# A change to a kernel

A Trainium2 kernel in raw Bass for eight cores. Each change is traced through the code before it is run; then its result is given, and at the end why.

## The inputs

From the reference program:

~~~python
D_MODEL = 1024
BATCH = 1
SEQ = 16384
DEPTH = 1
HEAD_DIM = 64
ATTN_GROUPS = ((128, 1), (512, 4), (2048, 16))
HEADS_PER_GROUP = 4
N_ATTN_HEADS = HEADS_PER_GROUP * len(ATTN_GROUPS)
ATTN_WIDTH = N_ATTN_HEADS * HEAD_DIM
ATTN_OUT_WIDTH = HEADS_PER_GROUP * HEAD_DIM
POOL_WINDOWS = (2, 4, 8, 16)
POOL_GROUP_WIDTH = D_MODEL // 16
POOL_WIDTH = POOL_GROUP_WIDTH * len(POOL_WINDOWS)
N_BRANCHES = 2
IN_WIDTH = 3 * ATTN_WIDTH + POOL_WIDTH + N_BRANCHES * D_MODEL
FFN_HIDDEN = -(-8 * D_MODEL // (3 * 256)) * 256
ROPE_THETA = 10000.0
EPS = 1e-6
NEG_INF = -1e30
kernel_name = "hybrid_dilated_attn_pool_gated_swiglu"
def setup_inputs(seed: int = 0) -> dict:
    key = jax.random.key(seed)
    ks = jax.random.split(key, 13)
    f32 = jnp.float32
    def w(k, shape, fan_in):
        return jax.random.normal(k, shape, f32) * (fan_in ** -0.5)
    def gain(k, n):
        return 1.0 + 0.1 * jax.random.normal(k, (DEPTH, n), f32)
    return {
        "x": jax.random.normal(ks[0], (BATCH, SEQ, D_MODEL), f32),
        "g_pre_mix": gain(ks[1], D_MODEL),
        "w_in": w(ks[2], (DEPTH, D_MODEL, IN_WIDTH), D_MODEL),
        "w_pool_mix": w(ks[3], (DEPTH, len(POOL_WINDOWS), POOL_GROUP_WIDTH, POOL_GROUP_WIDTH), POOL_GROUP_WIDTH),
        "pool_scale": gain(ks[4], POOL_WIDTH),
        "w_proj_attn": w(ks[5], (DEPTH, ATTN_OUT_WIDTH, D_MODEL), ATTN_OUT_WIDTH),
        "w_proj_pool": w(ks[6], (DEPTH, POOL_WIDTH, D_MODEL), POOL_WIDTH),
        "w_out": w(ks[7], (DEPTH, D_MODEL, D_MODEL), D_MODEL),
        "g_post_mix": gain(ks[8], D_MODEL),
        "g_pre_ffn": gain(ks[9], D_MODEL),
        "w_gate_up": w(ks[10], (DEPTH, D_MODEL, 2 * FFN_HIDDEN), D_MODEL),
        "w_down": w(ks[11], (DEPTH, FFN_HIDDEN, D_MODEL), FFN_HIDDEN),
        "g_post_ffn": gain(ks[12], D_MODEL),
    }
~~~

## The kernel

This version passes the check below. Parts that the changes do not touch are left out, as marked.

~~~python
import numpy as np
import concourse.bass as bass
import concourse.mybir as mybir
from concourse.bass_utils import run_bass_kernel_spmd
F32 = mybir.dt.float32
BF16 = mybir.dt.bfloat16
AF = mybir.ActivationFunctionType
ALU = mybir.AluOpType
NCORES = 8
S = 16384
D = 1024
T = S // NCORES
NT = T // 128
HT = 2048
FF = 2816
NJ = FF // 128
EPS = 1e-6
KB = 1024
# ... lines 19 to 24 left out
class Eng:
# ... lines 26 to 32 left out
    def wait(self, *evs):
        for ev in evs:
            if ev is None:
                continue
            if isinstance(ev, (list, tuple)):
                self.wait(*ev)
                continue
            key = id(ev.sem)
            if self.seen.get(key, 0) >= ev.val:
                continue
            self.seen[key] = ev.val
            sem, val = ev.sem, ev.val
            self.meta.append(("wait", id(sem), val))
            self.ops.append(lambda e, sem=sem, val=val: e.wait_ge(sem, val))
    def op(self, fn, waits=(), signal=True):
        self.wait(*waits)
        if signal:
            self.count += 1
            sem, val = self.sem, self.count
            self.meta.append(("inc", id(sem), 1))
            self.ops.append(lambda e, fn=fn, sem=sem: fn(e).then_inc(sem, 1))
            return Ev(sem, val)
        self.ops.append(lambda e, fn=fn: fn(e))
        return None
    def last(self):
        return Ev(self.sem, self.count) if self.count else None
    def dma(self, out, in_, dsem, waits=(), **kw):
        self.wait(*waits)
        dsem.count += 16
        sem = dsem.sem
        self.meta.append(("inc", id(sem), 16))
        self.ops.append(lambda e, out=out, in_=in_, sem=sem, kw=kw: e.dma_start(out=out, in_=in_, **kw).then_inc(sem, 16))
        return Ev(sem, dsem.count)
# ... lines 66 to 69 left out
class Prog:
# ... lines 71 to 76 left out
        self.sp = Eng("sync")
# ... lines 78 to 88 left out
    def dsem(self, name):
        return DSem(self.new_sem(name))
    def sb(self, name, shape, dtype, off):
        esz = 2 if dtype == BF16 else 4
        n = 1
        for s_ in shape[1:]:
            n *= s_
        assert off % 32 == 0, (name, off)
        assert off + n * esz <= ARENA_BYTES, (name, off, n * esz)
        self.nsb += 1
        return self.nc.alloc_sbuf_tensor_at("%s_%d" % (name, self.nsb), list(shape), dtype, offset=ARENA_BASE + off)
    def barrier(self):
        evs = [e.last() for e in self.cengs]
        for e in self.engs:
            e.wait(*evs)
    def check_deadlock(self):
# ... lines 105 to 107 left out
        while progress:
            progress = False
            for e in self.engs:
                while pos[e.name] < len(e.meta):
                    kind, sid, val = e.meta[pos[e.name]]
                    if kind == "wait":
                        if semv.get(sid, 0) >= val:
# ... lines 115 to 118 left out
                    else:
                        semv[sid] = semv.get(sid, 0) + val
# ... lines 121 to 125 left out
    def run(self):
        self.check_deadlock()
        nc = self.nc
        with nc.Block() as block:
# ... lines 130 to 138 left out
            def _(e):
# ... lines 140 to 142 left out
            def _(e):
# ... lines 144 to 146 left out
            def _(e):
# ... lines 148 to 151 left out
ARENA_BASE = 18432
ARENA_BYTES = 229376 - ARENA_BASE
class Ring:
    def __init__(self, items):
        self.items = list(items)
        self.free = [None] * len(self.items)
        self.i = 0
    def get(self):
        k = self.i % len(self.items)
        self.i += 1
        return k, self.items[k], self.free[k]
    def release(self, k, ev):
        self.free[k] = ev
def build_program(taps=(), stop_after=None):
    nc = bass.Bass("TRN2", target_bir_lowering=False)
    def din(name, shape, dt=F32):
        return nc.dram_tensor(name, list(shape), dt, kind="ExternalInput").ap()
    xh = din("xh", [HT, D])
    xo = din("xo", [T, D])
    wq_d = din("wq", [6, 128, 8, 128])
    wk_d = din("wk", [6, 128, 8, 128])
    wv_d = din("wv", [3, 128, 8, 256])
    wu_d = din("wu", [2, 128, 8, 128])
    wg_d = din("wg", [8, 128, 2, 8, 128])
    wmix_d = din("wmix", [4, 64, 64])
    wpa_d = din("wpa", [128, 2, D])
    sel_d = din("sel", [64, 2, 128])
    wpp_d = din("wpp", [128, 2, D])
    wout_d = din("wout", [128, 8, D])
    wgu_d = din("wgu", [NJ, 128, 2, 8, 128])
    wdn_d = din("wdn", [128, NJ, D])
    gpre_d = din("gpre", [128, 8])
    gffn_d = din("gffn", [128, 8])
    gpost_d = din("gpost", [128, D])
    gfin_d = din("gfin", [128, D])
# ... lines 187 to 194 stand in the diff
    out_d = nc.dram_tensor("out", [T, D], F32, kind="ExternalOutput").ap()
    x1s_d = nc.dram_tensor("x1s", [T, D], F32, kind="Internal").ap()
    tap_d = {}
    for name, shape, dt in taps:
        tap_d[name] = nc.dram_tensor("tap_" + name, list(shape), dt, kind="ExternalOutput").ap()
    P = Prog(nc)
    pe, act, dve, pool, sp = P.pe, P.act, P.dve, P.pool, P.sp
    d_tap = P.dsem("d_tap")
    def tap(name, ap):
        if name not in tap_d:
            return
        P.barrier()
        nd = len(tap_d[name].shape)
        idx = tuple(slice(None) for _ in range(nd))
        evt = sp.dma(tap_d[name][idx], ap, d_tap)
        for e_ in P.engs:
            e_.wait(evt)
    def finish():
        P.barrier()
# ... lines 214 to 216 left out
    pscm = nc.psum_tensor("ps", [128, 8, 512], F32)
    ps = pscm.__enter__()
    bank_free = [None] * 8
# ... lines 220 to 225 left out
    ident = P.sb("ident", [128, 128], BF16, take(256))
    rotm = P.sb("rotm", [128, 128], BF16, take(256))
    masks = P.sb("masks", [128, 4, 512], BF16, take(4096))
    gpre = P.sb("gpre", [128, 8], F32, take(32))
# ... lines 230 to 233 left out
    uh = P.sb("uh", [128, 2, 16], F32, take(128))
    ssA = P.sb("ssA", [128, 48], F32, take(192))
    msA = P.sb("msA", [128, 48], F32, take(192))
    rsA = P.sb("rsA", [128, 48], F32, take(192))
    nhalf = P.sb("nhalf", [128, 1], F32, take(64))
    onesf = P.sb("onesf", [128, 64], F32, take(256))
    wmixb = P.sb("wmixb", [128, 2, 128], BF16, take(512))
    assert o <= 6 * KB + 512, o
    o = 7 * KB
    R_HT = take(32 * KB)
    R_K = take(35328)
    R_Q = take(24 * KB)
    R_V = take(69 * 4 * 66 * 2)
    R_W = take(24 * KB)
    R_WS = take(8 * KB)
    R_ST = take(17 * KB)
# ... lines 250 to 256 stand in the diff
          P.sb("kT2", [128, 2, 4096], BF16, R_K + 8704 + 10240)]
    KOFF = [1920, 1536, 0]
    qT = P.sb("qT", [128, 6, 2048], BF16, R_Q)
    vA = P.sb("vA", [128, 69, 4, 66], BF16, R_V)
    d_c = P.dsem("d_const")
    act.dma(gpre[:, :], gpre_d[:, :], d_c)
    act.dma(gffn[:, :], gffn_d[:, :], d_c)
    act.dma(pscale[:, :], pscale_d[:, :], d_c)
    act.dma(invw[:, :], invw_d[:, :], d_c)
    ev_const = act.dma(invc[:, :, :], invc_d[:, :, :], d_c)
    ev_ms1 = dve.op(lambda e: e.memset(nhalf[:, :], -0.5))
    ev_ms2 = dve.op(lambda e: e.memset(onesf[:, :], 1.0))
    ev_ms3 = dve.op(lambda e: e.memset(vA[:, 48:69, :, 64:66], 1.0))
    ev_ms4 = dve.op(lambda e: e.memset(wmixb[:, :, :], 0.0))
    pool.wait(ev_ms1)
    dve.wait(ev_const)
# ... lines 273 to 316 stand in the diff
        if rstd_mode["act"]:
            e1 = act.op(lambda e: e.activation(out=msA[:, col:col + 1], in_=ssA[:, col:col + 1], func=AF.Sqrt, scale=1.0 / D, bias=EPS), waits=[ev_ss])
            return dve.op(lambda e: e.reciprocal(out=rsA[:, col:col + 1], in_=msA[:, col:col + 1]), waits=[e1])
        e1 = pool.op(lambda e: e.tensor_scalar(out=msA[:, col:col + 1], in0=ssA[:, col:col + 1], scalar1=1.0 / D, scalar2=EPS,
# ... lines 321 to 331 stand in the diff
        jl = junks if jl is None else jl
        st = junk_st if st is None else st
        k = st["i"] % 2
        st["i"] += 1
        ev = act.op(lambda e: e.activation(out=jl[k][:, :], in_=in_ap, func=AF.Square, accum_out=ssA[:, col:col + 1]),
# ... lines 337 to 405 stand in the diff
        pe.wait(fr, bank_free[bank], *extra_waits)
        ev = None
        for k in range(8):
            ev = pe.op(lambda e, k=k: e.matmul(ps[:, bank, 0:n], lhsT=wfn(k), rhs=rhsfn(k), start=(k == 0), stop=(k == 7)),
# ... lines 410 to 495 stand in the diff
        pe.wait(fr, bank_free[bank], *extra_waits)
        ev = None
        for k in range(8):
            ev = pe.op(lambda e, k=k: e.matmul(ps[:, bank, 0:256], lhsT=tok_ap_fn(k), rhs=wv_tile[:, g, k, :], start=(k == 0), stop=(k == 7)),
                       signal=(k == 7))
        src = ps[:, bank, 0:256].rearrange("p (h d) -> p h d", h=4)
        vflip[0] += 1
        if evac == "act" or (evac is None and vflip[0] % 2):
            ev2 = act.op(lambda e: e.activation(out=vA[:, blk, :, 0:64], in_=src, func=AF.Copy), waits=[ev])
        else:
            ev2 = dve.op(lambda e: e.tensor_copy(out=vA[:, blk, :, 0:64], in_=src), waits=[ev])
        pj_ring.release(k_, ev2)
        bank_free[bank] = ev2
        return ev2
    def blk_idx(g, s_, m):
        if g == 0:
            return 48 if m == 0 else m - 1
# ... lines 513 to 591 stand in the diff
        ev_uhc.append(dve.op(lambda e, c=c: e.tensor_copy(out=X[:, c, 0:16], in_=uh[:, c, :])))
        for b in range(4):
            k_, bank, ev = proj_fm(lambda k, c=c: wu_t[c][:, k, :], lambda k, b=b: hT[:, k, b * 512:(b + 1) * 512], 512)
            ev2 = act.op(lambda e, c=c, b=b, bank=bank: e.activation(out=X[:, c, 16 + b * 512:16 + (b + 1) * 512], in_=ps[:, bank, 0:512], func=AF.Copy),
                         waits=[ev])
            pj_ring.release(k_, ev2)
            bank_free[bank] = ev2
    ev_X = act.last()
# ... lines 600 to 603 left out
    L = 2064
    pev = [ev_X] + ev_uhc
    engs2 = [dve, pool]
    for c in range(2):
        eng = engs2[c]
        e1 = eng.op(lambda e, c=c: e.tensor_tensor(out=Y[:, 1:L], in0=X[:, c, 1:L], in1=X[:, c, 0:L - 1], op=ALU.add), waits=pev)
        if c == 0:
            e2 = eng.op(lambda e: e.tensor_tensor(out=Z[64:128, 3:L], in0=Y[64:128, 3:L], in1=Y[64:128, 1:L - 2], op=ALU.add), waits=[e1])
            fin = [(0, 64, Y), (64, 128, Z)]
            elast = e2
        else:
            e2 = eng.op(lambda e: e.tensor_tensor(out=Z[:, 3:L], in0=Y[:, 3:L], in1=Y[:, 1:L - 2], op=ALU.add), waits=[e1])
            e3 = eng.op(lambda e: e.tensor_tensor(out=Y[:, 7:L], in0=Z[:, 7:L], in1=Z[:, 3:L - 4], op=ALU.add), waits=[e2])
            e4 = eng.op(lambda e: e.tensor_tensor(out=Z[64:128, 15:L], in0=Y[64:128, 15:L], in1=Y[64:128, 7:L - 8], op=ALU.add), waits=[e3])
# ... lines 618 to 631 left out
        v_block(wvr, 0, lambda k, n=n: hT[:, k, n * 128:(n + 1) * 128], blk_idx(0, 0, 1 + n), evac="act")
    for rho in range(4):
        for n1 in range(4):
            v_block(wvr, 1, lambda k, rho=rho, n1=n1: hT[:, k, 512 * n1 + rho:512 * (n1 + 1):4], blk_idx(1, rho, 1 + n1), evac="act")
    for r in range(16):
        v_block(wvr, 2, lambda k, r=r: hT[:, k, r:2048:16], blk_idx(2, r, 1), evac="act")
    ev_z = pev
    for c in range(2):
# ... lines 640 to 646 stand in the diff
            bank_free[bank] = ev2
    P.barrier()
    acc = P.sb("acc", [128, 4, 2048], F32, R_W)
    PTc = [P.sb("PTc%d" % i, [128, 512], BF16, R_ST + i * KB) for i in range(3)]
    PTp = [P.sb("PTp%d" % i, [128, 512], BF16, R_ST + 4 * KB + i * KB) for i in range(3)]
    pt_free = [None, None, None]
    s_ring = Ring([(0, 1), (2, 3), (4, 5)])
    o_ring = Ring([6, 7])
# ... lines 655 to 663 left out
    def kcols(g, s_, slot, prev):
# ... lines 665 to 672 left out
        m = 0 if prev else 1
        return slice(r * 256 + 128 * m, r * 256 + 128 * (m + 1)), blk_idx(2, r, m)
    def acc_dst(g, s_, h):
        if g == 0:
            return acc[0:65, h, s_ * 512:(s_ + 1) * 512], None
        if g == 1:
            return acc[0:65, h, s_:2048:4], None
        a3 = acc[0:65, h, :].rearrange("p (a r) -> p r a", r=16)[:, 4 * s_:4 * s_ + 4, :]
# ... lines 681 to 687 stand in the diff
        pe.wait(frO, bank_free[bankO], ev_mc, ev_mp)
        ev = None
        for slot in range(4):
            _, bp = kcols(g, s_, slot, True)
            _, bc = kcols(g, s_, slot, False)
            pe.op(lambda e, slot=slot, bp=bp: e.matmul(ps[0:65, bankO, slot * 128:(slot + 1) * 128], lhsT=vA[:, bp, h, 0:65],
                                                       rhs=PTp[ub][:, slot * 128:(slot + 1) * 128], start=True, stop=False), signal=False)
            ev = pe.op(lambda e, slot=slot, bc=bc: e.matmul(ps[0:65, bankO, slot * 128:(slot + 1) * 128], lhsT=vA[:, bc, h, 0:65],
                                                            rhs=PTc[ub][:, slot * 128:(slot + 1) * 128], start=False, stop=True), signal=(slot == 3))
        pt_free[ub] = ev
        dst, rr = acc_dst(g, s_, h)
        src = ps[0:65, bankO, :]
        if rr is not None:
            src = src.rearrange(rr, r=4)
        if g == 0:
            ev2 = act.op(lambda e: e.activation(out=dst, in_=src, func=AF.Copy), waits=[ev])
            acc_g0_ev[0] = ev2
        else:
            ev2 = dve.op(lambda e: e.tensor_tensor(out=dst, in0=src, in1=dst, op=ALU.add), waits=[ev, acc_g0_ev[0]])
        o_ring.release(ko, ev2)
        bank_free[bankO] = ev2
        return ev2
    att_u = 0
    for g in range(3):
        for s_ in range(4):
            for h in range(4):
                ub = att_u % 3
                att_u += 1
                pr, hf = h // 2, h % 2
                p0 = 64 * hf
                ks, (bC, bP), frS = s_ring.get()
                pe.wait(frS, bank_free[bC], bank_free[bP])
                evs = None
                for slot in range(4):
                    qs = qcols(g, s_, slot)
                    kc, _ = kcols(g, s_, slot, False)
                    kp, _ = kcols(g, s_, slot, True)
# ... lines 725 to 728 left out
                ev_ec = act.op(lambda e, ub=ub, bC=bC: e.activation(out=PTc[ub][:, :], in_=ps[:, bC, :], func=AF.Exp, scale=0.125),
                               waits=[evs, pt_free[ub]])
# ... lines 731 to 735 left out
                ev_mc = dve.op(lambda e, ub=ub: e.tensor_tensor(out=PTc[ub][:, :], in0=PTc[ub][:, :], in1=masks[:, MC, :], op=ALU.mult), waits=[ev_ec])
                ev_mp = dve.op(lambda e, ub=ub, mp=mp: e.tensor_tensor(out=PTp[ub][:, :], in0=PTp[ub][:, :], in1=masks[:, mp, :], op=ALU.mult), waits=[ev_ep])
# ... lines 738 to 742 left out
    P.barrier()
# ... lines 744 to 758 left out
    d_wm2 = P.dsem("d_wm2")
# ... lines 760 to 762 left out
    d_wg = [P.dsem("d_wg%d" % i) for i in range(2)]
# ... lines 764 to 777 left out
    def norm_rows(h):
        hb = h % 2
        ev_ln = act.op(lambda e: e.activation(out=lnrow1[64:65, :], in_=acc[64:65, h, :], func=AF.Ln), waits=[ex_prev[0]])
        ev_ex = act.op(lambda e: e.activation(out=rrow[h][64:65, :], in_=lnrow1[64:65, :], func=AF.Exp, scale=-1.0), waits=[ev_ln])
# ... lines 782 to 786 left out
    def norm_apply(h):
# ... lines 788 to 790 left out
        for b in range(4):
            k_, bank, fr = pj_ring.get()
            pe.op(lambda e, b=b, bank=bank: e.matmul(ps[0:64, bank, 0:512], lhsT=onesb[64:65, 0:64], rhs=hirow[hb][64:65, b * 512:(b + 1) * 512],
                                                     start=True, stop=False), waits=[fr, bank_free[bank], ev_hi, ev_lo, ev_ob], signal=False)
            ev = pe.op(lambda e, b=b, bank=bank: e.matmul(ps[0:64, bank, 0:512], lhsT=onesb[64:65, 0:64], rhs=lorow[hb][64:65, b * 512:(b + 1) * 512],
                                                          start=False, stop=True))
            ev2 = dve.op(lambda e, b=b, bank=bank: e.tensor_tensor(out=oT[0:64, h, b * 512:(b + 1) * 512], in0=ps[0:64, bank, 0:512],
                                                                   in1=acc[0:64, h, b * 512:(b + 1) * 512], op=ALU.mult), waits=[ev])
# ... lines 799 to 888 left out
    xin = [P.sb("xin%d" % i, [128, D], F32, R_ST + i * 4 * KB) for i in range(4)]
# ... lines 890 to 911 left out
        ev = None
        for hf in range(2):
# ... lines 914 to 917 left out
    def norm_part(pr_, ev_mm, col, gvec, ev_g, b):
        yap = pair_ap(pr_)
        ev_sq = sq_accum(yap, col, [ev_mm], junks2, junk_st2)
        ev_rs = rstd_chain(ev_sq, col)
        ev_t = dve.op(lambda e: e.scalar_tensor_tensor(out=tb[b][:, :], in0=yap, scalar=rsA[:, col:col + 1], in1=gvec[:, :], op0=ALU.mult, op1=ALU.mult),
# ... lines 923 to 925 left out
        ev_o = pool.op(lambda e: e.tensor_tensor(out=outbuf[:, :], in0=tb[b][:, :], in1=xres[:, :], op=ALU.add), waits=[ev_t, ev_xres, out_free])
# ... lines 927 to 930 left out
        ev_o = add_part(ev_t, xres, ev_xres, outbuf, out_free, b)
# ... lines 932 to 934 left out
        col = ss_col[0] % 48
# ... lines 936 to 938 left out
        bank_free[pr_[0]] = ev_t
        bank_free[pr_[1]] = ev_t
# ... lines 941 to 943 left out
        xb = i % 3
        ev_o = add_part(ev_t, xin[b], ev_x, x1b[xb], x1b_free[xb], i % 3)
# ... lines 946 to 950 left out
        (i, b, ev_o, ev_st) = st
        col2 = ss_col[0] % 48
        ss_col[0] += 1
        ev_sq = sq_accum(x1b[b][:, :], col2, [ev_o], junks2, junk_st2)
        ev_rs = rstd_chain(ev_sq, col2)
        return (i, b, ev_st, col2, ev_rs)
    def wout_stage2b2(st):
        (i, b, ev_st, col2, ev_rs) = st
        b2 = i % 2
        ev_xs = act.op(lambda e: e.activation(out=xs2[b2][:, :], in_=x1b[b][:, :], func=AF.Copy, scale=rsA[:, col2:col2 + 1]), waits=[ev_rs, xs2_free[b2]])
        x1b_free[b] = [ev_xs, ev_st]
        k_, bank, fr = tr_ring2.get()
        psb = ps[:, bank, :].bitcast(BF16).rearrange("p (k t) -> p k t", k=8)
        pe.wait(ev_xs, fr, bank_free[bank])
        ev_tr = None
# ... lines 966 to 968 left out
        ev_ev = dve.op(lambda e: e.tensor_tensor(out=hT[:, :, i * 128:(i + 1) * 128], in0=psb, in1=gffn[:, :].unsqueeze(2).to_broadcast([128, 8, 128]), op=ALU.mult),
                       waits=[ev_tr])
        tr_ring2.release(k_, ev_ev)
        bank_free[bank] = ev_ev
    wgu_boot = [P.sb("wgub%d" % i, [128, 2, 8, 128], BF16, R_Q + i * 4 * KB) for i in range(2)]
    d_gub = [P.dsem("d_gub%d" % i) for i in range(2)]
    boot_ev = [pool.dma(wgu_boot[i][:, :, :, :], wgu_d[i], d_gub[i]) for i in range(2)]
    d_wd = P.dsem("d_wd")
    ev_gf = sp.dma(gfin[:, :], gfin_d[:, :], P.dsem("d_gfin"))
# ... lines 978 to 989 left out
    P.barrier()
# ... lines 991 to 996 left out
    d_gu = [P.dsem("d_gu%d" % i) for i in range(3)]
    gu_free = [None, None, None]
    sa_free = [None, None]
    d_x1i = [P.dsem("d_x1i%d" % i) for i in range(2)]
    d_out = [P.dsem("d_out%d" % i) for i in range(2)]
# ... lines 1002 to 1011 left out
    def issue_gu(idx):
        hf, j = loads[idx]
        b = idx % 3
        ld_ev[idx] = pool.dma(wgu[b][:, :, :, :], wgu_d[j], d_gu[b], waits=[gu_free[b]])
# ... lines 1016 to 1018 left out
    for hf in range(2):
        for j in range(NJ):
# ... lines 1021 to 1027 left out
            for b in range(2):
# ... lines 1029 to 1032 left out
                pe.wait(fra, bank_free[ba], bank_free[bb], ld_ev[idx])
                for k in range(8):
                    e1 = pe.op(lambda e, k=k, wbuf=wbuf, ba=ba, tok=tok: e.matmul(ps[:, ba, :], lhsT=wbuf[:, 0, k, :], rhs=hT[:, k, tok], start=(k == 0), stop=(k == 7)),
                               signal=(k == 7))
                for k in range(8):
                    e2 = pe.op(lambda e, k=k, wbuf=wbuf, bb=bb, tok=tok: e.matmul(ps[:, bb, :], lhsT=wbuf[:, 1, k, :], rhs=hT[:, k, tok], start=(k == 0), stop=(k == 7)),
                               signal=(k == 7))
                if b == 1:
                    gu_free[wb] = e2
                es = act.op(lambda e, ub=ub, ba=ba: e.activation(out=sa[ub][:, :], in_=ps[:, ba, :], func=AF.Silu), waits=[e1, sa_free[ub]])
# ... lines 1043 to 1049 left out
        for il in range(8):
            i = hf * 8 + il
            b = i % 2
            ev_x1 = sp.dma(xin[b][:, :], x1s_d[i * 128:(i + 1) * 128, :], d_x1i[b], waits=[xin_free[b], x1_store_ev[i]])
            kp, pr_, frp = pair_ring2.get()
            pe.wait(frp, bank_free[pr_[0]], bank_free[pr_[1]], ev_wd, ev_ff)
            ev = None
            for h2 in range(2):
                for j in range(NJ):
                    ev = pe.op(lambda e, j=j, h2=h2, pr_=pr_, il=il: e.matmul(ps[:, pr_[0] + h2, :], lhsT=ffT[:, j, il * 128:(il + 1) * 128],
                                                                               rhs=wdn[:, j, h2 * 512:(h2 + 1) * 512], start=(j == 0), stop=(j == NJ - 1)),
                               signal=(j == NJ - 1 and h2 == 1))
            col = ss_col[0] % 48
            ss_col[0] += 1
            ev_t, ev_o = norm_res(pr_, ev, col, gfin, ev_gf, xin[b], ev_x1, obuf[b], obuf_free[b], b)
# ... lines 1065 to 1068 left out
            ev_out = sp.dma(out_d[i * 128:(i + 1) * 128, :], obuf[b][:, :], d_out[b], waits=[ev_o])
            obuf_free[b] = ev_out
            out_evs.append(ev_out)
        dve.wait(pe.last())
    sp.wait(out_evs[-1], out_evs[-2])
    for e_ in P.cengs:
        e_.wait(out_evs[-1], out_evs[-2])
    P.run()
    pscm.__exit__(None, None, None)
    return nc
def _rope_tables():
    half = 32
    inv_freq = 10000.0 ** (-(np.arange(half, dtype=np.float64) * 2.0 / 64.0))
    pos = np.arange(-HT, S, dtype=np.float64)
    ang = pos[:, None] * inv_freq[None, :]
    cos = np.cos(ang).astype(np.float32)
    sin = np.sin(ang).astype(np.float32)
# ... lines 1086 to 1094 stand in the diff
    f = np.float32
    x = np.asarray(x, f).reshape(S, D)
    w_in = np.asarray(w_in, f)[0]
    def chunks(wcols, n):
        nc_ = wcols.shape[1] // n
        return np.ascontiguousarray(wcols.reshape(8, 128, nc_, n).transpose(2, 1, 0, 3))
    wq = chunks(w_in[:, 0:768], 128)
    wk = chunks(w_in[:, 768:1536], 128)
    wv = chunks(w_in[:, 1536:2304], 256)
    wu = chunks(w_in[:, 2304:2560], 128)
# ... lines 1105 to 1107 left out
    wmix = np.ascontiguousarray(np.asarray(w_pool_mix, f)[0])
# ... lines 1109 to 1121 left out
    gpre = fm(g_pre_mix[0])
# ... lines 1123 to 1129 left out
    C, Sn = _rope_tables()
    ident = np.eye(128, dtype=f)
    rotm = np.zeros((128, 128), f)
# ... lines 1133 to 1139 left out
    common = dict(wq=wq, wk=wk, wv=wv, wu=wu, wg=wg, wmix=wmix, wpa=wpa, sel=sel, wpp=wpp, wout=wout, wgu=wgu, wdn=wdn,
                  gpre=gpre, gffn=gffn, gpost=gpost, gfin=gfin, pscale=pscale, invw=invw, ident=ident, rotm=rotm)
    in_maps = []
    for c in range(NCORES):
        mH = mP if c > 0 else np.zeros_like(mP)
        masks = np.zeros((128, 4, 512), f)
        masks[:, 0] = np.tile(mC, (1, 4))
        masks[:, 1] = np.tile(mP, (1, 4))
        masks[:, 2] = np.tile(mH, (1, 4))
        masks[:, 3] = np.concatenate([mH, mP, mP, mP], axis=1)
        xo = x[c * T:(c + 1) * T]
        xh_ = x[c * T - HT:c * T] if c > 0 else np.zeros((HT, D), f)
        tpos = np.arange(16, dtype=f) + c * T
        cnt = np.minimum(tpos[None, :] + 1.0, wpart[:, None])
# ... lines 1154 to 1160 stand in the diff
           g_post_mix, g_pre_ffn, w_gate_up, w_down, g_post_ffn):
    in_maps = _host_inputs(x, g_pre_mix, w_in, w_pool_mix, pool_scale, w_proj_attn, w_proj_pool, w_out,
                           g_post_mix, g_pre_ffn, w_gate_up, w_down, g_post_ffn)
    nc = build_program()
    res = run_bass_kernel_spmd(nc, in_maps, core_ids=list(range(NCORES)))
    out = np.concatenate([np.asarray(r["out"], np.float32) for r in res.results], axis=0)
    return out.reshape(1, S, D)
~~~

## The check

Each version is built for the chip and then run in the instruction-level simulator with its race detector on. The run must end, and the outputs must be finite and agree with the reference within bounds. A version can fail by a data race, a semaphore race, a deadlock, NaN or inf, wrong values, a read of memory that it has not written, or a refusal by the build. The simulator fills memory that was never written with NaN and refuses most reads of bytes that still belong to an earlier tile.

## Change 1, to the kernel above

~~~diff
--- before.py
+++ after.py
@@ -187,8 +187,8 @@
     pscale_d = din("pscale", [128, 2])
     invw_d = din("invw", [128, 2])
     invc_d = din("invc", [128, 2, 16])
-    cos_d = din("cost", [128, HT + T])
-    sin_d = din("sint", [128, HT + T])
+    cos_d = din("cost", [3, 128, HT + T])
+    sin_d = din("sint", [3, 128, HT + T])
     ident_d = din("ident", [128, 128])
     rotm_d = din("rotm", [128, 128])
     masks_d = din("masks", [128, 4, 512])
@@ -250,7 +250,8 @@
     R_ZT = take(8 * KB)
     R_YP = take(8 * KB)
     R_PT = take(4 * KB)
-    assert o <= ARENA_BYTES, o
+    R_END = o
+    assert o + 2 * KB <= ARENA_BYTES, o
     hT = P.sb("hT", [128, 8, 2048], BF16, R_HT)
     kT = [P.sb("kT0", [128, 2, 2176], BF16, R_K),
           P.sb("kT1", [128, 2, 2560], BF16, R_K + 8704),
@@ -273,44 +274,22 @@
     wqk = P.sb("wqk", [128, 12, 8, 128], BF16, R_W)
     wvr = P.sb("wvr", [128, 3, 8, 256], BF16, R_YP)
     wu_t = [P.sb("wu%d" % i, [128, 8, 128], BF16, R_WS + i * 2 * KB) for i in range(2)]
-    pq = []
-    pq_sem = {}
-    pq_ev = {}
-    pq_left = {}
-    def pq_add(group, out, in_, waits=()):
-        if group not in pq_sem:
-            pq_sem[group] = P.dsem("d_pq_" + group)
-            pq_left[group] = 0
-        pq_left[group] += 1
-        pq.append((group, out, in_, waits))
-    def pq_issue(n=1):
-        for _ in range(n):
-            if not pq:
-                return
-            group, out, in_, waits = pq.pop(0)
-            pq_ev[group] = pool.dma(out, in_, pq_sem[group], waits=list(waits))
-            pq_left[group] -= 1
-    def pq_need(group):
-        while pq_left[group] > 0:
-            pq_issue(1)
-        return pq_ev[group]
-    pq_add("ident", ident[:, :], ident_d[:, :])
-    pq_add("rotm", rotm[:, :], rotm_d[:, :])
-    for c in (10, 11):
-        pq_add("wk2", wqk[:, c, :, :], wk_d[c - 6])
-    for g in range(3):
-        pq_add("wv", wvr[:, g, :, :], wv_d[g])
-    for c in (8, 9, 6, 7):
-        pq_add("wk%d" % ((c - 6) // 2), wqk[:, c, :, :], wk_d[c - 6])
-    for c in range(2):
-        pq_add("wu", wu_t[c][:, :, :], wu_d[c])
-    for c in range(6):
-        pq_add("wq", wqk[:, c, :, :], wq_d[c])
-    pq_add("masks", masks[:, :, :], masks_d[:, :, :])
-    for g in range(4):
-        c, hf = g // 2, g % 2
-        pq_add("wmix", wmixb[64 * hf:64 * hf + 64, c, 64 * hf:64 * hf + 64], wmix_d[g, :, :], waits=[ev_ms4])
-    pe.wait(pq_need("ident"))
+    wld_ev = {}
+    wld_sem = {}
+    def wload(group, out, in_, waits=()):
+        if group not in wld_sem:
+            wld_sem[group] = P.dsem("d_w_" + group)
+        wld_ev[group] = pool.dma(out, in_, wld_sem[group], waits=list(waits))
+    def load_wk(g):
+        for c in (6 + 2 * g, 7 + 2 * g):
+            wload("wk%d" % g, wqk[:, c, :, :], wk_d[c - 6])
+    def load_wv(g):
+        wload("wv%d" % g, wvr[:, g, :, :], wv_d[g])
+    def load_wq(g):
+        for c in (2 * g, 2 * g + 1):
+            wload("wq%d" % g, wqk[:, c, :, :], wq_d[c])
+    wload("ident", ident[:, :], ident_d[:, :])
+    pe.wait(wld_ev["ident"])
     ss_col = [0]
     rstd_mode = {"act": False}
     def rstd_chain(ev_ss, col):
@@ -321,11 +300,11 @@
                                                op0=ALU.mult, op1=ALU.add), waits=[ev_ss])
         e2 = pool.op(lambda e: e.tensor_tensor(out=rsA[:, col:col + 1], in0=msA[:, col:col + 1], in1=nhalf[:, :], op=ALU.pow), waits=[e1])
         return e2
-    NXB = 4
-    NXB_MAX = 10
-    xst = [P.sb("xst%d" % i, [128, D], F32, (R_ST + i * 4 * KB) if i < 2 else (R_ZT + (i - 2) * 4 * KB)) for i in range(NXB)]
-    xst += [P.sb("xst%d" % (4 + i), [128, D], F32, R_HT + i * 4 * KB) for i in range(NXB_MAX - NXB)]
+    NXB = 10
+    xst = [P.sb("xst%d" % i, [128, D], F32, (R_ST + i * 4 * KB) if i < 2 else (R_ZT + (i - 2) * 4 * KB)) for i in range(4)]
+    xst += [P.sb("xst%d" % (4 + i), [128, D], F32, R_HT + i * 4 * KB) for i in range(NXB - 4)]
     xsb = [P.sb("xsb%d" % i, [128, D], BF16, R_ST + 8 * KB + i * 2 * KB) for i in range(2)]
+    xsb.append(P.sb("xsb2", [128, D], BF16, R_END))
     junks = [P.sb("junk%d" % i, [128, D], BF16, R_ST + 12 * KB + i * 2 * KB) for i in range(2)]
     junk_st = {"i": 0, "ev": [None, None]}
     def sq_accum(in_ap, col, waits, jl=None, st=None):
@@ -337,69 +316,47 @@
                     waits=list(waits) + [st["ev"][k]])
         st["ev"][k] = ev
         return ev
-    d_x = [P.dsem("d_x%d" % i) for i in range(NXB_MAX)]
-    xst_free = [None] * NXB_MAX
-    pa_nxb = [NXB]
-    xsb_free = [None, None]
+    d_x = [P.dsem("d_x%d" % i) for i in range(NXB)]
+    xst_free = [None] * NXB
+    xsb_free = [None, None, None]
     tr_ring = Ring([0, 1])
-    pa_state = {"q": [], "n": 0, "lag": 1}
-    def pa_stage2(pd):
-        (xin, xb, col, ev_rs, gvec, dst, dst_col, b2, n) = pd
-        if n % 2 == 0 or pa_state.get("all_act"):
-            ev_xs = act.op(lambda e: e.activation(out=xsb[b2][:, :], in_=xin[:, :], func=AF.Copy, scale=rsA[:, col:col + 1]),
-                           waits=[ev_rs, xsb_free[b2]])
+    hTh = P.sb("hTh", [128, 8, 2048], BF16, R_Q)
+    NTH = HT // 128
+    xld, xnorm, hev = {}, {}, {}
+    def x_buf(i):
+        return i % NXB if i < NTH else (i - NTH) % 4
+    def x_load(i):
+        xb = x_buf(i)
+        src = xh[i * 128:(i + 1) * 128, :] if i < NTH else xo[(i - NTH) * 128:(i - NTH + 1) * 128, :]
+        xld[i] = sp.dma(xst[xb][:, :], src, d_x[xb], waits=[xst_free[xb]])
+    def x_sq(i):
+        col = ss_col[0] % 48
+        ss_col[0] += 1
+        ev_sq = sq_accum(xst[x_buf(i)][:, :], col, [xld[i]])
+        xnorm[i] = (col, rstd_chain(ev_sq, col))
+    def x_tr(i, on_act):
+        xb, b3 = x_buf(i), i % 3
+        col, ev_rs = xnorm[i]
+        if on_act:
+            ev_xs = act.op(lambda e: e.activation(out=xsb[b3][:, :], in_=xst[xb][:, :], func=AF.Copy, scale=rsA[:, col:col + 1]),
+                           waits=[ev_rs, xsb_free[b3]])
         else:
-            ev_xs = dve.op(lambda e: e.tensor_scalar(out=xsb[b2][:, :], in0=xin[:, :], scalar1=rsA[:, col:col + 1], scalar2=None, op0=ALU.mult),
-                           waits=[ev_rs, xsb_free[b2]])
+            ev_xs = dve.op(lambda e: e.tensor_scalar(out=xsb[b3][:, :], in0=xst[xb][:, :], scalar1=rsA[:, col:col + 1], scalar2=None, op0=ALU.mult),
+                           waits=[ev_rs, xsb_free[b3]])
         xst_free[xb] = ev_xs
         k_, bank, fr = tr_ring.get()
         psb = ps[:, bank, :].bitcast(BF16).rearrange("p (k t) -> p k t", k=8)
-        pe.wait(ev_xs, fr, bank_free[bank])
-        ev_tr = None
+        pe.wait(ev_xs, fr)
         for k in range(8):
-            ev_tr = pe.op(lambda e, k=k: e.transpose(out=psb[:, k, :], in_=xsb[b2][:, k * 128:(k + 1) * 128], identity=ident[:, :]),
+            ev_tr = pe.op(lambda e, k=k: e.transpose(out=psb[:, k, :], in_=xsb[b3][:, k * 128:(k + 1) * 128], identity=ident[:, :]),
                           signal=(k == 7))
-        xsb_free[b2] = ev_tr
-        ev_ev = dve.op(lambda e: e.tensor_tensor(out=dst[:, :, dst_col:dst_col + 128], in0=psb,
-                                                 in1=gvec[:, :].unsqueeze(2).to_broadcast([128, 8, 128]), op=ALU.mult), waits=[ev_tr])
+        xsb_free[b3] = ev_tr
+        dst, c0 = (hTh, i * 128) if i < NTH else (hT, (i - NTH) * 128)
+        ev_ev = dve.op(lambda e: e.tensor_tensor(out=dst[:, :, c0:c0 + 128], in0=psb,
+                                                 in1=gpre[:, :].unsqueeze(2).to_broadcast([128, 8, 128]), op=ALU.mult), waits=[ev_tr])
         tr_ring.release(k_, ev_ev)
         bank_free[bank] = ev_ev
-        return ev_ev
-    def pa_issue_load(src_rows, idx):
-        xb = idx % pa_nxb[0]
-        return sp.dma(xst[xb][:, :], src_rows, d_x[xb], waits=[xst_free[xb]])
-    def norm_transpose_tile(ev_ld, gvec, dst, dst_col, idx):
-        xb = idx % pa_nxb[0]
-        xin = xst[xb]
-        col = ss_col[0] % 48
-        ss_col[0] += 1
-        ev_sq = sq_accum(xin[:, :], col, [ev_ld])
-        ev_rs = rstd_chain(ev_sq, col)
-        n = pa_state["n"]
-        pa_state["n"] += 1
-        pa_state["q"].append((xin, xb, col, ev_rs, gvec, dst, dst_col, n % 2, n))
-        while len(pa_state["q"]) > pa_state["lag"]:
-            pa_stage2(pa_state["q"].pop(0))
-    def pa_flush():
-        while pa_state["q"]:
-            pa_stage2(pa_state["q"].pop(0))
-    def phase_a(src, ntiles, gvec, dst, between=None, pq_from=0, nxb=NXB, lag=1):
-        pa_nxb[0] = nxb
-        pa_state["lag"] = lag
-        NXB = nxb
-        lds = {}
-        for i in range(min(NXB - lag, ntiles)):
-            lds[i] = pa_issue_load(src[i * 128:(i + 1) * 128, :], i)
-        for i in range(ntiles):
-            if i >= pq_from:
-                pq_issue(2 if len(pq) > 12 else 1)
-            norm_transpose_tile(lds[i], gvec, dst, i * 128, i)
-            j = i + NXB - lag
-            if j < ntiles:
-                lds[j] = pa_issue_load(src[j * 128:(j + 1) * 128, :], j)
-            if between is not None:
-                between(i)
-        pa_flush()
+        hev[i] = ev_ev
     pj_ring = Ring([2, 3, 4, 5, 6, 7])
     def proj_fm(wfn, rhsfn, n, extra_waits=()):
         k_, bank, fr = pj_ring.get()
@@ -410,86 +367,74 @@
                        signal=(k == 7))
         return k_, bank, ev
     RS = R_V + 8 * KB
-    cs = [[P.sb("cos%d" % i, [128, 512], F32, RS + 0 * KB + i * 2 * KB), P.sb("sin%d" % i, [128, 512], F32, RS + 4 * KB + i * 2 * KB)]
-          for i in range(2)]
+    CS_OFF = [RS, RS + 4 * KB, R_V, R_V + 4 * KB]
+    cs = [[P.sb("cos%d" % i, [128, 512], F32, CS_OFF[i]), P.sb("sin%d" % i, [128, 512], F32, CS_OFF[i] + 2 * KB)] for i in range(4)]
     qb_t = [P.sb("qb%d" % i, [128, 512], BF16, RS + 8 * KB + i * KB) for i in range(2)]
     t1_t = [P.sb("t1_%d" % i, [128, 512], F32, RS + 10 * KB + i * 2 * KB) for i in range(2)]
     assert RS + 14 * KB <= R_V + 25344
     t2_t = [P.sb("t2b_%d" % i, [128, 512], F32, R_WS + 4 * KB + i * 2 * KB) for i in range(2)]
-    d_cs = [P.dsem("d_cs%d" % i) for i in range(2)]
-    cs_free = [None, None]
-    cs_i = [0]
-    def load_tables(col0, n=512):
-        b = cs_i[0] % 2
-        cs_i[0] += 1
-        sp.dma(cs[b][0][:, 0:n], cos_d[:, col0:col0 + n], d_cs[b], waits=[cs_free[b]])
-        ev = sp.dma(cs[b][1][:, 0:n], sin_d[:, col0:col0 + n], d_cs[b])
-        return b, ev
+    d_cs = [P.dsem("d_cs%d" % i) for i in range(4)]
+    cs_free = [None] * 4
+    cs_left = [0] * 4
+    def load_tables(b, g, col0, n=512, waits=()):
+        assert cs_left[b] == 0
+        cs_left[b] = 4 if col0 >= HT else 2
+        sp.dma(cs[b][0][:, 0:n], cos_d[g, :, col0:col0 + n], d_cs[b], waits=[cs_free[b], *waits])
+        return b, sp.dma(cs[b][1][:, 0:n], sin_d[g, :, col0:col0 + n], d_cs[b])
+    DIL = (1, 4, 16)
+    def streams(ap, g):
+        r = DIL[g]
+        return ap if r == 1 else ap.rearrange("p (j r) -> p r j", r=r)
+    def by_stream(ap, g):
+        r = DIL[g]
+        return ap if r == 1 else ap.rearrange("p (r j) -> p r j", r=r)
     def q_dst(c, b):
         g = c // 2
-        if g == 0:
-            return qT[:, c, b * 512:(b + 1) * 512]
-        if g == 1:
-            return (qT[:, c, :].rearrange("p (r L) -> p r L", r=4)[:, :, b * 128:(b + 1) * 128], 4)
-        return (qT[:, c, :].rearrange("p (r L) -> p r L", r=16)[:, :, b * 32:(b + 1) * 32], 16)
+        n = 512 // DIL[g]
+        return by_stream(qT[:, c, :], g)[..., b * n:(b + 1) * n]
     def k_dst(g, pr, e0, n):
-        if g == 0:
-            return kT[0][:, pr, e0 - KOFF[0]:e0 - KOFF[0] + n]
-        if g == 1:
-            j0 = (e0 - KOFF[1]) // 4
-            return (kT[1][:, pr, :].rearrange("p (r L) -> p r L", r=4)[:, :, j0:j0 + n // 4], 4)
-        a0 = e0 // 16
-        return (kT[2][:, pr, :].rearrange("p (r L) -> p r L", r=16)[:, :, a0:a0 + n // 16], 16)
+        j0, m = (e0 - KOFF[g]) // DIL[g], n // DIL[g]
+        return by_stream(kT[g][:, pr, :], g)[..., j0:j0 + m]
     rope_state = {"pending": None, "u": 0, "qb_free": [None, None], "t1_free": [None, None], "t2_free": [None, None]}
     def rope_finish(pd):
-        (ub, n, bankA, kA, evA, ev_qb, csb, ev_cs, dst, users) = pd
+        (ub, n, g, bankA, kA, evA, ev_qb, csb, ev_cs, dst) = pd
         kB, bankB, frB = pj_ring.get()
         ev_rot = pe.op(lambda e: e.matmul(ps[:, bankB, 0:n], lhsT=rotm[:, :], rhs=qb_t[ub][:, 0:n], start=True, stop=True),
-                       waits=[ev_qb, frB, bank_free[bankB]])
+                       waits=[ev_qb, frB, bank_free[bankB], wld_ev["rotm"]])
         rope_state["qb_free"][ub] = ev_rot
         ev_t1 = dve.op(lambda e: e.tensor_tensor(out=t1_t[ub][:, 0:n], in0=ps[:, bankA, 0:n], in1=cs[csb][0][:, 0:n], op=ALU.mult),
-                       waits=[evA, ev_cs, rope_state["t1_free"][ub]])
+                       waits=[evA, ev_qb, ev_cs, rope_state["t1_free"][ub]])
         ev_t2 = dve.op(lambda e: e.tensor_tensor(out=t2_t[ub][:, 0:n], in0=ps[:, bankB, 0:n], in1=cs[csb][1][:, 0:n], op=ALU.mult),
                        waits=[ev_rot, rope_state["t2_free"][ub]])
         pj_ring.release(kA, ev_t1)
         bank_free[bankA] = ev_t1
         pj_ring.release(kB, ev_t2)
         bank_free[bankB] = ev_t2
-        if isinstance(dst, tuple):
-            dst_ap, rr = dst
-            i0 = t1_t[ub][:, 0:n].rearrange("p (j r) -> p r j", r=rr)
-            i1 = t2_t[ub][:, 0:n].rearrange("p (j r) -> p r j", r=rr)
-            ev_o = pool.op(lambda e: e.tensor_tensor(out=dst_ap, in0=i0, in1=i1, op=ALU.add), waits=[ev_t1, ev_t2])
-        else:
-            ev_o = pool.op(lambda e: e.tensor_tensor(out=dst, in0=t1_t[ub][:, 0:n], in1=t2_t[ub][:, 0:n], op=ALU.add), waits=[ev_t1, ev_t2])
+        cs_free[csb] = ev_t2
+        cs_left[csb] -= 1
+        ev_o = pool.op(lambda e: e.tensor_tensor(out=dst, in0=by_stream(t1_t[ub][:, 0:n], g), in1=by_stream(t2_t[ub][:, 0:n], g), op=ALU.add),
+                       waits=[ev_t1, ev_t2])
         rope_state["t1_free"][ub] = ev_o
         rope_state["t2_free"][ub] = ev_o
-        users.append(ev_t2)
-        return ev_o
-    def rope_unit(wfn, rhsfn, n, csb, ev_cs, dst, users, extra_waits=()):
+        rope_state["out"] = ev_o
+    def rope_unit(chunk, src, n, g, tab, dst, waits):
         u = rope_state["u"]
         rope_state["u"] += 1
         ub = u % 2
-        kA, bankA, evA = proj_fm(wfn, rhsfn, n, extra_waits)
-        if rope_state.get("qb_dve"):
-            ev_qb = dve.op(lambda e: e.tensor_copy(out=qb_t[ub][:, 0:n], in_=ps[:, bankA, 0:n]), waits=[evA, rope_state["qb_free"][ub]])
-        else:
-            ev_qb = act.op(lambda e: e.activation(out=qb_t[ub][:, 0:n], in_=ps[:, bankA, 0:n], func=AF.Copy),
-                           waits=[evA, rope_state["qb_free"][ub]])
-        prev = rope_state["pending"]
-        rope_state["pending"] = (ub, n, bankA, kA, [evA, ev_qb], ev_qb, csb, ev_cs, dst, users)
-        if prev is not None:
-            return rope_finish(prev)
-        return None
+        k_, bank, fr = pj_ring.get()
+        pe.wait(fr, bank_free[bank], *waits)
+        for k in range(8):
+            ev = pe.op(lambda e, k=k: e.matmul(by_stream(ps[:, bank, 0:n], g), lhsT=wqk[:, chunk, k, :], rhs=streams(src[:, k, :], g),
+                                               start=(k == 0), stop=(k == 7)), signal=(k == 7))
+        ev_qb = act.op(lambda e: e.activation(out=qb_t[ub][:, 0:n], in_=ps[:, bank, 0:n], func=AF.Copy),
+                       waits=[ev, rope_state["qb_free"][ub]])
+        rope_flush()
+        rope_state["pending"] = (ub, n, g, bank, k_, ev, ev_qb, tab[0], tab[1], dst)
     def rope_flush():
         prev = rope_state["pending"]
         rope_state["pending"] = None
         if prev is not None:
-            return rope_finish(prev)
-        return None
-    hTh = P.sb("hTh", [128, 8, 2048], BF16, R_Q)
-    phase_a(xh, HT // 128, gpre, hTh, pq_from=9, nxb=NXB_MAX, lag=2)
-    pe.wait(dve.last())
+            rope_finish(prev)
     vflip = [0]
     def v_block(wv_tile, g, tok_ap_fn, blk, extra_waits=(), evac=None):
         k_, bank, fr = pj_ring.get()
@@ -513,79 +458,115 @@
         if g == 1:
             return 49 + s_ if m == 0 else 16 + 4 * s_ + (m - 1)
         return 53 + s_ if m == 0 else 32 + s_
-    users = []
-    items = []
-    blk_state = {}
-    def it_tables(col0, n=512):
-        def f():
-            blk_state["cs"] = load_tables(col0, n)
-        return f
-    def it_rope(wfn, rhsfn, n, dst, ew):
-        def f():
-            csb, ev_cs = blk_state["cs"]
-            rope_unit(wfn, rhsfn, n, csb, ev_cs, dst, users, extra_waits=ew())
-        return f
-    def it_endblk():
-        def f():
+    def k_halo(buf, g, e0, n):
+        tab = load_tables(buf, g, e0, n)
+        return [lambda pr=pr: rope_unit(6 + 2 * g + pr, hTh[:, :, e0:e0 + n], n, g, tab, k_dst(g, pr, e0, n),
+                                        [wld_ev["wk%d" % g], [hev[t] for t in range(e0 // 128, (e0 + n) // 128)]]) for pr in range(2)]
+    def v_halo(g, r, evac):
+        v_block(wvr, g, lambda k: hTh[:, k, KOFF[g] + r:2048:DIL[g]], blk_idx(g, r, 0), extra_waits=[wld_ev["wv%d" % g]], evac=evac)
+    for i in range(4):
+        x_load(i)
+    k2 = [k_halo(0, 2, 0, 512)]
+    for i in range(4, NXB):
+        x_load(i)
+    k2.append(k_halo(1, 2, 512, 512))
+    wplan = {0: lambda: load_wk(2), 1: lambda: wload("rotm", rotm[:, :], rotm_d[:, :]), 4: lambda: load_wv(2),
+             8: lambda: load_wk(1), 10: lambda: load_wv(1), 12: lambda: load_wk(0), 14: lambda: load_wv(0)}
+    for s_ in range(NTH + 2):
+        if s_ < NTH:
+            x_sq(s_)
+            if s_ in wplan:
+                wplan[s_]()
+        i = s_ - 2
+        if i < 0:
+            continue
+        x_tr(i, i % 3 == 0)
+        if i + NXB < NTH:
+            x_load(i + NXB)
+        if i >= 10 and i < 14:
+            x_load(NTH + i - 10)
+        if i > 4 and i % 4 in (1, 2):
+            k2[i // 4 - 1][i % 4 - 1]()
+        if i > 4 and i % 4 == 3:
             rope_flush()
-            cs_free[blk_state["cs"][0]] = users[-1]
-        return f
-    for b in range(4):
-        items.append(it_tables(b * 512))
-        for pr in range(2):
-            items.append(it_rope(lambda k, pr=pr: wqk[:, 10 + pr, k, :], lambda k, b=b: hTh[:, k, b * 512:(b + 1) * 512], 512,
-                                 k_dst(2, pr, b * 512, 512), lambda: [pq_need("wk2"), pq_need("rotm")]))
-        if b == 3:
-            for pr in range(2):
-                items.append(it_rope(lambda k, pr=pr: wqk[:, 8 + pr, k, :], lambda k: hTh[:, k, 1536:2048], 512,
-                                     k_dst(1, pr, 1536, 512), lambda: [pq_need("wk1")]))
-        items.append(it_endblk())
-    items.append(it_tables(1920, 128))
-    for pr in range(2):
-        items.append(it_rope(lambda k, pr=pr: wqk[:, 6 + pr, k, :], lambda k: hTh[:, k, 1920:2048], 128, kT[0][:, pr, 0:128], lambda: [pq_need("wk0")]))
-    items.append(it_endblk())
-    items.append(lambda: v_block(wvr, 0, lambda k: hTh[:, k, 1920:2048], blk_idx(0, 0, 0), extra_waits=[pq_need("wv")], evac="dve"))
-    for rho in range(4):
-        items.append(lambda rho=rho: v_block(wvr, 1, lambda k, rho=rho: hTh[:, k, 1536 + rho:2048:4], blk_idx(1, rho, 0), extra_waits=[pq_need("wv")], evac="dve"))
+            if i < 15:
+                k2.append(k_halo(i // 4 % 2 ^ 1, 2, (i // 4 + 1) * 512, 512))
+    k1 = k_halo(0, 1, 1536, 512)
+    for f in k2[3]:
+        f()
+    rope_flush()
+    k0 = k_halo(1, 0, 1920, 128)
+    for c in range(2):
+        wload("wu", wu_t[c][:, :, :], wu_d[c])
+    for g in (2, 1, 0):
+        load_wq(g)
+    wload("masks", masks[:, :, :], masks_d[:, :, :])
+    for g in range(4):
+        c, hf = g // 2, g % 2
+        wload("wmix", wmixb[64 * hf:64 * hf + 64, c, 64 * hf:64 * hf + 64], wmix_d[g, :, :], waits=[ev_ms4])
+    rstd_mode["act"] = True
+    own = NTH
+    def it_u(c):
+        k_, bank, fr = pj_ring.get()
+        pe.wait(fr, bank_free[bank], wld_ev["wu"])
+        for k in range(8):
+            ev = pe.op(lambda e, k=k: e.matmul(ps[:, bank, 0:16], lhsT=wu_t[c][:, k, :], rhs=hTh[:, k, 2032:2048], start=(k == 0), stop=(k == 7)), signal=(k == 7))
+        ev2 = dve.op(lambda e: e.tensor_copy(out=uh[:, c, :], in_=ps[:, bank, 0:16]), waits=[ev])
+        pj_ring.release(k_, ev2)
+        bank_free[bank] = ev2
+    own_next = [0]
+    def own_tile():
+        i = own + own_next[0]
+        if own_next[0] < NT:
+            x_sq(i)
+        if 1 <= own_next[0] <= NT:
+            x_tr(i - 1, True)
+            if own_next[0] + 3 < NT:
+                x_load(i + 3)
+        own_next[0] += 1
     for r in range(16):
-        items.append(lambda r=r: v_block(wvr, 2, lambda k, r=r: hTh[:, k, r:2048:16], blk_idx(2, r, 0), extra_waits=[pq_need("wv")], evac="dve"))
-    def it_u(c):
-        def f():
-            k_, bank, ev = proj_fm(lambda k, c=c: wu_t[c][:, k, :], lambda k: hTh[:, k, 2032:2048], 16, extra_waits=[pq_need("wu")])
-            ev2 = dve.op(lambda e, c=c, bank=bank: e.tensor_copy(out=uh[:, c, :], in_=ps[:, bank, 0:16]), waits=[ev])
-            pj_ring.release(k_, ev2)
-            bank_free[bank] = ev2
-        return f
+        v_halo(2, r, "dve" if r % 2 else "act")
+        if r % 4 == 3:
+            own_tile()
+    for f in k1:
+        f()
+    own_tile()
+    for r in range(4):
+        v_halo(1, r, "dve")
+        rope_flush()
+    k0[0]()
+    q_order = [(b, g) for b in range(4) for g in (2, 1, 0)]
+    tabs = {}
+    def own_tables(q, waits=()):
+        if q < len(q_order):
+            b, g = q_order[q]
+            tabs[q] = load_tables(q % 4, g, HT + b * 512, 512, waits)
+    own_tables(0)
+    k0[1]()
+    own_tile()
+    rope_flush()
+    own_tables(1)
+    v_halo(0, 0, "dve")
     for c in range(2):
-        items.append(it_u(c))
-    def between(i):
-        for _ in range(3):
-            if items:
-                items.pop(0)()
-    pa_state["all_act"] = True
-    rope_state["qb_dve"] = True
-    rstd_mode["act"] = True
-    phase_a(xo, NT, gpre, hT, between=between)
-    while items:
-        items.pop(0)()
-    pa_state["all_act"] = False
-    rope_state["qb_dve"] = False
+        it_u(c)
+    ev_hTh = pe.last()
+    pool.wait(ev_hTh)
+    nu = 0
+    for q, (b, g) in enumerate(q_order):
+        for c in (6 + 2 * g, 7 + 2 * g, 2 * g, 2 * g + 1):
+            dst = q_dst(c, b) if c < 6 else k_dst(g, c % 2, HT + b * 512, 512)
+            rope_unit(c, hT[:, :, b * 512:(b + 1) * 512], 512, g, tabs[q], dst,
+                      [wld_ev["wk%d" % g], wld_ev["wq%d" % g], [hev[own + 4 * b + t] for t in range(4)]])
+            if c == 6 + 2 * g:
+                own_tables(q + 2, [ev_hTh])
+            if nu % 12 in (1, 4, 6, 9):
+                own_tile()
+            nu += 1
+    rope_flush()
     rstd_mode["act"] = False
-    P.barrier()
-    users = []
-    for b in range(4):
-        csb, ev_cs = load_tables(HT + b * 512)
-        for c in range(12):
-            if c < 6:
-                dst = q_dst(c, b)
-            else:
-                dst = k_dst((c - 6) // 2, (c - 6) % 2, HT + b * 512, 512)
-            rope_unit(lambda k, c=c: wqk[:, c, k, :], lambda k, b=b: hT[:, k, b * 512:(b + 1) * 512], 512, csb, ev_cs, dst, users,
-                      extra_waits=[pq_need("wq")])
-        rope_flush()
-        cs_free[csb] = users[-1]
-    P.barrier()
+    dve.wait(rope_state["out"], pe.last())
     ev_ones = dve.op(lambda e: e.memset(vA[:, 0:48, :, 64:66], 1.0))
+    act.wait(ev_ones)
     X = P.sb("X", [128, 2, 2064], F32, R_W)
     ev_uhc = []
     for c in range(2):
@@ -640,7 +621,7 @@
         for b in range(4):
             k_, bank, fr = pj_ring.get()
             ev = pe.op(lambda e, c=c, b=b, bank=bank: e.matmul(ps[:, bank, 0:512], lhsT=wmixb[:, c, :], rhs=zT[:, c, b * 512:(b + 1) * 512], start=True, stop=True),
-                       waits=[fr, bank_free[bank], pq_need("wmix")] + ev_z)
+                       waits=[fr, bank_free[bank], wld_ev["wmix"]] + ev_z)
             ev2 = act.op(lambda e, c=c, b=b, bank=bank: e.activation(out=ypool[:, c, b * 512:(b + 1) * 512], in_=ps[:, bank, 0:512], func=AF.Copy,
                                                                       scale=pscale[:, c:c + 1]), waits=[ev])
             pj_ring.release(k_, ev2)
@@ -681,7 +662,7 @@
         return a3, "p (r a) -> p r a"
     att_q = []
     acc_g0_ev = [None]
-    dve.wait(pq_need("masks"))
+    dve.wait(wld_ev["masks"])
     def att_finish(pd):
         (g, s_, h, ub, ev_mc, ev_mp) = pd
         ko, bankO, frO = o_ring.get()
@@ -1086,9 +1067,13 @@
     d = np.arange(128) % 64
     i = d % 32
     sgn = np.where(d < 32, -1.0, 1.0).astype(np.float32)
-    C = np.ascontiguousarray(cos[:, i].T)
-    Sn = np.ascontiguousarray((sin[:, i] * sgn[None, :]).T)
-    return C, Sn
+    C = cos[:, i].T
+    Sn = (sin[:, i] * sgn[None, :]).T
+    by = [np.arange(512).reshape(512 // r, r).T.reshape(-1) for r in (1, 4, 16)]
+    def stacked(t):
+        t = t.reshape(128, -1, 512)
+        return np.stack([t[:, :, o].reshape(128, -1) for o in by])
+    return stacked(C), stacked(Sn)
 _PROG_CACHE = {}
 def _host_inputs(x, g_pre_mix, w_in, w_pool_mix, pool_scale, w_proj_attn, w_proj_pool, w_out,
                  g_post_mix, g_pre_ffn, w_gate_up, w_down, g_post_ffn):
@@ -1154,7 +1139,7 @@
         invc = np.ascontiguousarray((1.0 / cnt).astype(f).reshape(2, 128, 16).transpose(1, 0, 2))
         m = dict(common)
         m.update(xh=np.ascontiguousarray(xh_), xo=np.ascontiguousarray(xo), masks=masks, invc=invc,
-                 cost=np.ascontiguousarray(C[:, c * T:c * T + HT + T]), sint=np.ascontiguousarray(Sn[:, c * T:c * T + HT + T]))
+                 cost=np.ascontiguousarray(C[:, :, c * T:c * T + HT + T]), sint=np.ascontiguousarray(Sn[:, :, c * T:c * T + HT + T]))
         in_maps.append(m)
     return in_maps
 def kernel(x, g_pre_mix, w_in, w_pool_mix, pool_scale, w_proj_attn, w_proj_pool, w_out,
~~~

### Trace

1. The hunks in order.
   - `cost`/`sint` gain a leading axis of 3.
   - `R_END` is added, with 2 KiB beyond it.
   - The `pq` queue becomes `wload` with per-group semaphores (`wk0-2`, `wv0-2`, `wq0-2` and others).
   - `NXB = 10`, with a third `xsb` at `R_END`.
   - `phase_a` becomes `x_load`/`x_sq`/`x_tr`; `bank_free` leaves the transpose wait.
   - Four table buffers, two of them at `R_V`.
   - Rope matmuls now emit stream order.
   - The item list becomes an explicit schedule, and the barriers around own rope go.
   - `wmix` and `masks` waits are renamed; the host permutes the tables.

2. Space. `o` starts at 7168. Adding 32768, 35328, 24576, 36432 (36480 rounded to 64), 24576, 8192, 17408, 8192, 8192 and 4096 gives 206976 with rounding. Adding 2048 gives 209024, and the arena is 229376 - 18432 = 210944. It fits, and 206976 is a multiple of 32.

3. Table layout. The host index is `arange(512).reshape(512 // r, r).T`, so position rr*(512/r)+j holds token j*r+rr. The matmul reads `"p (j r) -> p r j"` and writes `"p (r j) -> p r j"`, the same order. Table slices must start on a 512 block when r > 1: 0, 512, 1024, 1536 and 2048+512b all do. The slice at 1920 has g = 0, where the order is identity. Core offsets c*2048 are also aligned. The length 18432 is 36 blocks.

4. Destinations. For g=1, halo e0=1536 gives j0=0, m=128; own b=0 gives j0=128; b=3 ends at 640 = 2560/4. For g=2, own b=3 ends at 256 = 4096/16. For g=0, the end is 128+2048 = 2176. `q_dst` uses n = 512, 128, 32. The Pool add has [128, r, m] on all three operands, all in SBUF. Each matmul output is at most 512 fp32, one bank. Values and shapes agree.

5. Do halo loads reuse buffers safely? Trip i=0: `x_tr(0)` sets `xst_free[0]`, then tile 10 loads into slot 0. Trip i=5 loads tile 15 into slot 5. At i=10, after `x_tr(10)`, own tile 16 loads into slot 0; at i=13 tile 19 takes slot 3. Every load waits on the preceding consumer, whose `ev_rs` follows the square pass. Each slot has its own DMA semaphore, and its previous count was waited for.

6. Is a table buffer overwritten early? Buffer 0 starts with e0=0; units run at i=5,6, the flush at 7, then the 1024 table is loaded with `i // 4 % 2 ^ 1` = 0. At i=11 the value is 1, for 1536. `k1` takes buffer 0 after the flush at 15, and `k0` takes buffer 1 after the flush of `k2[3]`. `own_tables(0)` follows the flushes in the `v_halo(1, r)` loop. `own_tables(1)` follows `k0[1]` and a flush. For own q, the first unit flushes the last of q-1, then q+2 loads the buffer of q-2, whose four units are finished. The assertion holds each time. `cs_free` is `ev_t2`, behind the cosine reader on DVE. Both loads add 16 and the event is the full 32, as the DMA page of the Trainium skill requires.

7. Buffers 2 and 3 and `qT` lie over `hTh`, which spans `R_Q` plus the first 8 KiB of `R_V`. Could they overwrite unread halo? `ev_hTh = pe.last()` follows all `v_halo`, rope and `it_u` reads, and the last matmul of `it_u(1)` signals. Pool has `pool.wait(ev_hTh)` before any `qT` write, and loads for q=2 onward carry `[ev_hTh]`. PE had waited for `hev[15]`, so DVE's writes into `hTh` are ordered too.

8. `hT` overlaps xst 4 to 9. The first own write, tile 16, waits for its transposes, which wait for an ACT copy. That copy comes after ACT's copy of tile 15 (15 % 3 == 0) on the counted ACT semaphore. Tile 14 was read by DVE and that read was consumed by PE earlier. The overlap is ordered.

9. Are producers present before readers? `k2[0]` runs at i=5 with hev 0..3; `k2[1]` at 9 with 4..7; `k2[2]` at 13 with 8..11; `k2[3]` after the loop with 12..15. `v_halo` names no `hev`, but PE has just waited for `hev[15]`, a DVE count covering all. Group loads `wk2`, `rotm`, `wv2`, `wk1`, `wv1`, `wk0`, `wv0` are issued before their `wld_ev` lookups, and shared group semaphores are awaited only at their totals.

10. Own tiles. Calls n=0..5 precede the main loop, giving transposes 16..20; b=0 needs 16..19. Calls 6..9 reach 24 and b=1 needs up to 23. Calls 10..13 reach 28 and b=2 needs 27. Calls 14..16 reach 31; n=17 does nothing. Loads: n=1 frees slot 0 and loads tile 20 there; n=12 loads tile 31. All are present.

11. PSUM. Banks 0 and 1 belong to `tr_ring` alone here, so `fr` equals the dropped `bank_free`. In `rope_finish`, `ev_t1` waits for `ev_qb`, so ACT and DVE do not read bank A together; the PSUM page of the Trainium skill names that pairing as a collision. A pending bank A is released within three gets of a six-slot ring: with `k1[1]` pending, one `v_halo(1, 0)` get and the rotation get intervene. No wrap reaches it.

12. The removed barrier after own rope. `dve.wait(rope_state["out"], pe.last())` precedes the `vA[:, 0:48]` memset, and `act.wait(ev_ones)` precedes ACT's `X` and `vA` writes. That covers `t1` (Pool reads), `qb` (PE reads), `cs` (DVE reads) and `wqk` under `X`. `xsb` readers are PE and so covered. The placement of `Y` and `Z` is in left-out lines 600 to 603; their first writes wait for `ev_X` and `ev_uhc`, which follow PE, ACT and Pool rope work. `kT` and `qT` reach attention through the later `P.barrier()`.

13. Late-bound lambdas: `x_tr`, `rope_unit`, `it_u` and `v_halo` capture function locals or defaults, so later loops cannot alter them. Waits name only events already created, in program order, so no cycle forms. The `[..., a:b]` indexing on an access pattern is builder behaviour the Trainium skill does not say.

14. Forecast: nothing traced leads to a failure. The riskiest new access is the table DMA and Pool output over `hTh`; `pool.wait(ev_hTh)` and `own_tables(q + 2, [ev_hTh])` close it. The version is expected to pass, the remaining doubt being the unseen placements.

Verdict before the run: it passes the check (chance of passing: 85 in 100).

### Result

The version passed the check. It also gave the right result on a Trainium2 chip.

## Why change 1 passed

A near version failed with a data race:

~~~text
PsumBankConflict: PSUM bank conflict (core 0): DVE READ(ps) and the earlier PE WRITE(ps) both use PSUM bank 5, partitions 0-31, and nothing orders them: the earlier instruction is PE instruction #417 and engine DVE is only synchronized with PE instructions through #409.
Prior Instruction I-633 :  PE Matmult out=[dt.float32@ps_set+2560:[[4096, 128], [1, 128]]] in=[dt.bfloat16@hTh_41_83_set+16256:[[16384, 128], [1, 128]], dt.bfloat16@wqk_22_64_set+7040:[[12288, 128], [1, 128]]] start_tensor_calc=False stop_tensor_calc=True tile_size=(128, 128) tile_position=(0, 0)  update:S[p_tensor]++1
[cut]
~~~

From that version to this one:

~~~diff
--- before.py
+++ after.py
@@ -534,4 +534,5 @@
     for r in range(4):
         v_halo(1, r, "dve")
+        rope_flush()
     k0[0]()
     q_order = [(b, g) for b in range(4) for g in (2, 1, 0)]
~~~

The closest danger is the rope unit left pending after `k1`. Its PSUM bank is released only in `rope_finish`, but `Ring.get()` hands out a slot with its last recorded free event and never checks that the slot's current holder has released it. That rule is in the code.

`pj_ring` has six banks. By `k1`, 32 gets have been made: 16 for the four `k2` blocks and 16 for `v_halo(2, r, ...)`. `k1[0]` takes bank 4, `k1[1]` bank 5, and the rotation of `k1[0]` bank 6.

With `rope_flush()` in the `v_halo(1, r, "dve")` loop, bank 5 is released after one V block and one rotation get. Without it, the four V blocks take banks 7, 2, 3 and 4, and `k0[0]` gets bank 5 with a stale free event. PE overwrites it before `rope_finish` issues the cosine multiply for `k1[1]`.

The message shows this: out offset 2560 is bank 5, `hTh` offset 16256 is k=7 at column 1920, and `wqk` offset 7040 is chunk 6, k=7, so the write is `k0[0]`. The DVE read is likely `ev_t1` of `k1[1]`; the message does not name it. The ring wait would be missing in any timing. Where the PE write lands before the DVE read, the first 128 columns of that projection are lost, which gives wrong K values as well as a bank conflict.

The trace in hindsight. The forecast was right. Step 11 decided it: "with `k1[1]` pending, one `v_halo(1, 0)` get and the rotation get intervene". Recounted with the rotation get of `k1[0]`, that is three gets before release, in a six-slot ring. Step 12 rested partly on left-out lines for `Y` and `Z`, and step 13 left `[..., a:b]` indexing open; the pass settles that the builder accepts it and that the checker finds no fault in the placement. The closing step named the `hTh` overlay as riskiest, yet the near version broke at the ring.

To carry over. When work that holds a ring slot is deferred and other users of the same ring are scheduled between its start and its finish, count the gets up to the release against the ring's length, because this `Ring` returns a stale free event once it wraps onto an unreleased slot.
